# A change to a kernel

A Trainium2 kernel in Tile. Each change is traced through the code before it is run; then its result is given, and at the end why.

## The inputs

From the reference program:

~~~python
D_MODEL = 1024
BATCH = 1
SEQ = 256
DEPTH = 2
GRID_W = 64
CTX_LEN = 256
D_CONV = 512
CONV_K = 31
D_SSD = 512
SSD_HEADDIM = 64
SSD_HEADS = D_SSD // SSD_HEADDIM
SSD_GROUPS = 2
SSD_STATE = 128
SSD_CONV_K = 5
SSD_CHUNK = 128
D_BC = SSD_GROUPS * SSD_STATE
D_XBC = D_SSD + 2 * D_BC
D_MIX = D_CONV + D_SSD
D_IN = 2 * D_CONV + D_SSD + D_XBC + 2 * SSD_HEADS
MOE_GROUPS = 4
MOE_PER_GROUP = 4
N_EXPERTS = MOE_GROUPS * MOE_PER_GROUP
MOE_TOPK = 2
EXPERT_FF = 256
RMS_EPS = 1e-6
LN_EPS = 1e-5
DEPTH_2 = 4
CHUNK = 64
N_MIXERS = 3
EPS = 1e-6
N_FOX = (DEPTH_2 + 2) // 3
N_S5 = (DEPTH_2 + 1) // 3
N_POOL = DEPTH_2 // 3
FOX_HEADS = 16
FOX_HEAD_DIM = D_MODEL // FOX_HEADS
Q_BLOCK = 128
FOX_IN = 3 * D_MODEL + FOX_HEADS
FORGET_BIAS_CENTER = 3.0
S5_GROUP = 16
S5_GROUPS = D_MODEL // S5_GROUP
S5_STATE = 64
S5_DT_MIN = 1e-3
S5_DT_MAX = 1e-1
POOL_WINDOWS = (2, 4, 8, 16)
POOL_GROUPS = len(POOL_WINDOWS)
POOL_WIDTH = D_MODEL // POOL_GROUPS
F32 = jnp.float32
def setup_inputs(seed=0):
    out = dict(first_inputs(seed))
    for name, value in second_inputs(seed + 1).items():
        if name != "x":
            out[name + "_2"] = value
    return out
def setup_inputs(seed=0):
    import zlib
    import numpy as np
    out = dict(_drawn_inputs(seed))
    spreads = {}
    factors = {'g_mix': 3.019,
     'conv_ln_g': 5.606,
     'conv_ln_b': 5.427,
     'ssd_conv_b': 7.797,
     'd_skip': 64.0,
     'ssd_norm_g': 8.363,
     'b_router_group': 39.857,
     'b_router_expert': 27.828,
     's5_a_re_2': 64.0,
     's5_b_re_2': 2.92,
     's5_b_im_2': 2.849,
     's5_c_re_2': 2.9,
     's5_c_im_2': 2.858,
     'pool_b_2': 8.0,
     'g_ffn': 4.906,
     'conv_b': 2.727}
    for name, (base, spread) in spreads.items():
        noise = np.random.default_rng([zlib.crc32(name.encode()), seed]).standard_normal(out[name].shape)
        drawn = base * np.exp(spread * noise) if base else spread * noise
        out[name] = jnp.asarray(drawn.astype(out[name].dtype))
    for name, factor in factors.items():
        out[name] = (out[name] * factor).astype(out[name].dtype)
    return out
~~~

## The kernel

This version passes the check below. Parts that the changes do not touch are left out, as marked.

~~~python
from contextlib import ExitStack
import concourse.bass as bass
import concourse.tile as tile
from concourse import mybir
from concourse._compat import with_exitstack
F32 = mybir.dt.float32
F32R = mybir.dt.float32r
I32 = mybir.dt.int32
BF16 = mybir.dt.bfloat16
AF = mybir.ActivationFunctionType
ALU = mybir.AluOpType
AX = mybir.AxisListType
PSUM = bass.MemoryType.PSUM
P = 128
D = 1024
KC = D // P
T = 256
# ... lines 18 to 22 left out
N_EXP = 16
class Net:
    def __init__(self, ctx, tc, inp, out):
# ... lines 26 to 28 left out
        self.dp = ctx.enter_context(tc.tile_pool(name="scratch", bufs=1, space=bass.MemoryType.DRAM))
# ... lines 30 to 32 left out
    def mm3(self, out, wh, wl, xh, xl, start, stop):
        self.mm(out, wh, xh, start, False)
        self.mm(out, wh, xl, False, False)
        self.mm(out, wl, xh, False, stop)
    def split(self, hi, lo, src, lo_eng=None):
        self.nc.scalar.activation(hi, src, AF.Copy)
        (lo_eng or self.nc.vector).tensor_tensor(lo, src, hi.bitcast(F32), op=ALU.subtract)
    def wpool(self, c, raw, w):
        self.wp = c.enter_context(self.tc.tile_pool(name="weights", bufs=1))
        self.wbufs = raw, w
    def raw(self, src, a, n):
        r = self.wp.tile([P, a, n], F32, name="raw", tag="raw", bufs=self.wbufs[0])
        self.nc.sync.dma_start(r, src)
        return r
    def piece(self, src, shape, lo_eng=None, pool=None):
        p, n = pool or (self.wp, self.wbufs[1])
        wh = p.tile([P] + shape, F32R, name="wh", tag="wh", bufs=n)
        wl = p.tile([P] + shape, F32R, name="wl", tag="wl", bufs=n)
        self.split(wh, wl, src, lo_eng)
        return wh, wl
# ... lines 53 to 92 left out
    def rstd(self, r, ps, n, eps=0):
        self.nc.scalar.activation(r, ps, AF.Sqrt, bias=self.eps[:, eps:eps + 1], scale=1.0 / n)
# ... lines 95 to 113 left out
                    self.tmp = c2.enter_context(tc.tile_pool(name="tmp", bufs=1))
# ... lines 115 to 158 left out
    def ada(self, l):
# ... lines 160 to 162 left out
        raw = [None]
        def prep(u):
            g, half, q = u // 4, u // 2 % 2, u % 2
            if q == 0:
                raw[0] = self.raw(w[:, 4 * half:4 * half + 4, 512 * g:512 * g + 512], 4, 512)
            r = raw[0][:, 2 * q:2 * q + 2]
            return r if l else self.piece(r, [2, 512], nc.gpsimd if u >= 16 or u % 3 == 1 else None)
        def turn(b, a0, a1):
            pv = self.PV[l]
            pt = self.pm.tile([P, 4, P], F32, name="adat", tag=self.mmtag)
            for j in range(4):
                nc.tensor.transpose(pt[:, j], rows[:, j], self.ident)
            pt = pt.rearrange("p j (a r) -> p a j r", r=32)
            o = AD[:, 16 * b:16 * b + 16].rearrange("p (a j) s -> p a j s", j=4)
            for a in range(a0, a1):
                nc.vector.tensor_tensor(o[:, a], pt[:, a, :, 0:2], pv["b_ada"][:, 16 * b + 4 * a:16 * b + 4 * a + 4, None].to_broadcast([P, 4, 2]), op=ALU.add)
            if l == 0:
                nc.vector.tensor_tensor(o, o, pt[:, :, :, 2:4], op=ALU.add)
            if b != 1 and a0 == 0:
                n, at, gn = (0, 8, "g_mix") if b == 0 else (1, 32, "g_ffn")
                nc.vector.scalar_tensor_tensor(A[:, n], AD[:, at:at + 8], 1.0, pv[gn][:, :, None].to_broadcast([P, 8, 2]),
                                               op0=ALU.add, op1=ALU.mult)
        ready = ps = None
        for u in range(48):
            cur = ready or prep(u)
# ... lines 188 to 191 left out
            for kk in range(2):
                k = 2 * (u % 4) + kk
                if l:
                    self.mm(ps[0:2], self.sc2[:, k], cur[:, kk], k == 0, k == 7)
                else:
                    self.mm(ps, self.sc4[:, k], cur[0][:, kk], k == 0, False)
                    self.mm(ps, self.sc4[:, k], cur[1][:, kk], False, k == 7)
            if u % 4 == 3:
                a, n = u // 4 % 4, 2 if l else 4
                nc.scalar.activation(rows[32 * a:32 * a + n], ps[0:n].rearrange("p (j n) -> p j n", j=4), AF.Copy)
            if u == 39 and l:
                self.turns.append((turn, 2, 0, 2))
            elif u % 16 == 15:
                self.turns.append((turn, u // 16, 2 if u == 47 and l else 0, 4))
# ... lines 206 to 210 left out
    def fill(self, n, hold=False):
        for m in range(n):
            self.hold = hold and m == n - 1
            for g in self.adag:
                if next(g, self) is not self:
# ... lines 216 to 227 left out
    def ssq_end(self):
        r = self.rs1 = self.rsn[:, :self.ssn * T]
        self.nc.scalar.activation(r, self.ssq, AF.Sqrt, bias=self.eps[:, 0:1], scale=1.0 / D)
        self.nc.vector.reciprocal(r, r)
    def modulated(self, l, which, streams, out_f=None, each=None, xs=None):
# ... lines 233 to 236 left out
        for k in range(KC):
            t = self.tmp.tile([P, n], F32, name="nrm", tag="t2", bufs=self.t2b)
            f = self.tmp.tile([P, n], F32, name="nrmf", tag="t2", bufs=self.t2b) if out_f is None else out_f[:, k, :n]
            for s in range(streams):
                sl = slice(s * T, s * T + T)
                shift, scale = self.vec(l, 3 * which, k, s), self.A[l][:, which, k, s:s + 1]
                (nc.gpsimd if s else nc.vector).tensor_tensor(t[:, sl], self.hs[s][:, k], r[:, sl], op=ALU.mult)
                if s:
                    nc.scalar.activation(f[:, sl], t[:, sl], AF.Identity, bias=shift, scale=scale)
                else:
                    nc.vector.tensor_scalar(f[:, sl], t[:, sl], scale, shift, op0=ALU.mult, op1=ALU.add)
# ... lines 248 to 253 left out
    def mixer(self, l):
        nc, i = self.nc, self.i
        last = l == 1
        NS = 1 if last else 2
        NX = T * NS
        win = i["w_in"][l].rearrange("(k p) n -> p k n", p=P)
        wdr = self.raw(i[f"vec{l}"][:, VEC:VEC + KC * 16].rearrange("p (k n) -> p k n", k=KC), KC, 16)
        wd = self.wp.tile([P, KC, 32], F32R, name="wd32", tag="wh", bufs=self.wbufs[1])
        self.split(wd[:, :, 0:16], wd[:, :, 16:32], wdr)
        rug = [self.raw(win[:, :, at:at + 256], KC, 256) for at in (0, 512)]
        w0 = [self.piece(r[:, :, 0:P], [KC, P]) for r in rug]
        p0 = [self.pm.tile([P, NX], F32, name="proj", tag="mm") for _ in range(2)]
        pt = self.pm.tile([32, 4 * P], F32, name="tmw", tag="mm")
        def first(k, xh, xl):
            self.mm(pt, wd[:, k], xh[:, k], k == 0, False)
            self.mm(pt, wd[:, k], xl[:, k], False, k == KC - 1)
            for q in range(2):
                self.mm3(p0[q], w0[q][0][:, k], w0[q][1][:, k], xh[:, k, :NX], xl[:, k, :NX], k == 0, k == KC - 1)
# ... lines 272 to 276 left out
        bc = lambda t: t[:, None, :].to_broadcast([P, 4, 16])
# ... lines 278 to 280 left out
        nc.vector.tensor_tensor(dt, pd[:, :, 0:16], bc(pv["dtb"]), op=ALU.add)
        nc.vector.tensor_tensor(dt, dt, pd[:, :, 16:32], op=ALU.add)
        self.softplus(dt, dt, [4, 16])
        nc.vector.tensor_tensor(dta, dt, bc(a), op=ALU.mult)
        l0 = [True] + 35 * [False]
        def proj(wh, wl, n):
            ps = self.pm.tile([P, n], F32, name="proj", tag="mm")
            for k in range(KC):
                if k in (2, 6) and not last:
                    self.fill(1, l0.pop())
                self.mm3(ps, wh[:, k], wl[:, k], xh[:, k, :n], xl[:, k, :n], k == 0, k == KC - 1)
# ... lines 292 to 294 left out
        def conv(n):
            while n and convs:
                if next(convs[0], self) is self:
# ... lines 298 to 302 left out
        for c in range(4):
            b = c % 2
            if c == 2:
                rug = [self.raw(win[:, :, at:at + 256], KC, 256) for at in (256, 768)]
            pu, pg = p0 if c == 0 else [proj(*self.piece(r[:, :, b * P:b * P + P], [KC, P], nc.gpsimd if False else None), NX) for q, r in enumerate(rug)]
# ... lines 308 to 312 left out
        for a in range(4):
            r = self.raw(win[:, :, 1536 + 256 * a:1792 + 256 * a], KC, 256)
            for b in range(2):
                c = 2 * a + b
                ns = 1 if last and c >= 6 else 2
                ps = proj(*self.piece(r[:, :, b * P:b * P + P], [KC, P], nc.gpsimd if last else None), ns * T)
# ... lines 319 to 322 left out
        for a in range(2):
            r = self.raw(win[:, :, 1024 + 256 * a:1280 + 256 * a], KC, 256)
            for b in range(2):
                ps = proj(*self.piece(r[:, :, b * P:b * P + P], [KC, P], nc.gpsimd if last else None), NX)
# ... lines 327 to 344 left out
        ws, ps = {}, {}
        def wout(m, k0, k1):
            if k0 == 0:
                if m % 2 == 0:
                    ws["raw"] = self.raw(wo[:, :, P * m:P * m + 256], KC, 256)
                ws[m] = self.piece(ws["raw"][:, :, m % 2 * P:m % 2 * P + P], [KC, P])
                ps[m] = self.pm.tile([P, NX], F32, name="wout", tag="mm")
            for k in range(k0, k1):
                self.mm3(ps[m], ws[m][0][:, k], ws[m][1][:, k], mh[:, k, :NX], ml[:, k, :NX], k == 0, k == KC - 1)
# ... lines 354 to 380 left out
    def softplus(self, out, x, shape, pool=None):
# ... lines 382 to 385 left out
        nc.scalar.activation(e, e, AF.Exp, scale=-1.0)
# ... lines 387 to 443 left out
    def conv5(self, l, c, ps, xbc, ns):
# ... lines 445 to 448 left out
        nc.scalar.activation(xr[:, :, 2:T + 2], ps.rearrange("p (s t) -> p s t", s=ns), AF.Copy)
# ... lines 450 to 455 left out
    def conv_norm(self, l, cz, NX):
# ... lines 457 to 462 left out
        nc.scalar.activation(mu, pm, AF.Copy, scale=1.0 / 512)
# ... lines 464 to 466 left out
        ps = self.pm.tile([P, NX], F32, name="ssq", tag="mm")
# ... lines 468 to 475 left out
        self.rstd(r, ps, 512, eps=1)
# ... lines 477 to 480 left out
        for c in range(4):
            nc.scalar.activation(cz[:, c, :NX], cz[:, c, :NX], AF.Silu, bias=pv["ln_b"][:, c:c + 1], scale=pv["ln_g"][:, c:c + 1])
    def decays(self, dta, NS):
        nc, tmp, pm = self.nc, self.tmp, self.pm
        def parts(t, src):
            nc.gpsimd.memset(t.bitcast(F32), 0.0)
            nc.scalar.activation(t[0:16], src, AF.Copy)
# ... lines 488 to 509 left out
        for q in range(2):
            nc.scalar.activation(cols[:, q], pc[:, q], AF.Copy, scale=1.0 if q else -1.0)
# ... lines 512 to 520 left out
    def ssd(self, l, xbc, xdt, cz, dt, dta, rows, NS, ssq, conv, cnorm):
        nc, pv, tmp, pm = self.nc, self.PV[l], self.tmp, self.pm
# ... lines 523 to 530 left out
        def states():
            pw = pm.tile([P, 2, 16], F32, name="pw", tag="mm")
            self.mm(pw[:, 0, 0:8], self.GT, dta[:, 2, 0:8], True, False)
            self.mm(pw[:, 0, 0:8], self.ones, dta[:, 3, 0:8], False, False)
            self.mm(pw[:, 1, 0:8], self.GT, dta[:, 3, 0:8], False, False)
            self.mm(pw[:, 0, 8:16], self.LT, dta[:, 2, 8:16], False, False)
            self.mm(pw[:, 1, 8:16], self.LT, dta[:, 3, 8:16], False, False)
            self.mm(pw[:, 1, 8:16], self.ones, dta[:, 2, 8:16], False, True)
            wst = tmp.tile([P, 2, 16], F32, name="wst")
            nc.scalar.activation(wst, pw, AF.Exp)
            nc.vector.tensor_tensor(wst, wst, dt[:, 2:4], op=ALU.mult)
            yield
            for j in (2, 3):
                pt = pm.tile([P, 512], F32, name="ptx", tag="mm")
                js = slice(j * P, j * P + P)
                for c in range(4):
                    nc.tensor.transpose(pt[:, c * P:c * P + P], xbc[:, c, js], self.ident)
                for d in range(2):
                    nc.vector.tensor_tensor(hd(xw[:, j - 2, d]), hd(pt), wst[:, j - 2, 8 * d:8 * d + 8, None].to_broadcast([P, 8, 64]), op=ALU.mult)
                pb = pm.tile([P, 2, P], F32, name="ptb", tag="mm")
                for g in range(2):
                    nc.tensor.transpose(pb[:, g], xbc[:, 4 + g, js], self.ident)
                nc.scalar.activation(bt[:, j - 2], pb, AF.Copy)
                yield
            for d in range(2):
                ph = pm.tile([P, 512], F32, name="ph", tag="mm")
                for g in range(2):
                    gs = slice(g * T, g * T + T)
                    for j in range(2):
                        self.mm(ph[:, gs], bt[:, j, g], xw[:, j, d, gs], j == 0 and g == 0, j == 1)
                nc.scalar.activation(h0[:, d], ph, AF.Copy)
                yield
# ... lines 563 to 572 left out
        def carry(c):
# ... lines 574 to 576 left out
            for e in range(2):
# ... lines 578 to 582 left out
                nc.scalar.activation(eA[hs], pA[hs], AF.Copy)
# ... lines 584 to 611 left out
                pys[s, c] = pm.tile([P, T], F32, name="py", tag="mm")
# ... lines 613 to 623 left out
        live, n, before = [], 0, states()
# ... lines 625 to 627 left out
        while todo or live or later:
            if todo:
                live.insert(0, head(n, *todo.pop(0)))
            live = [g for g in live if next(g, self) is not self]
            while sums:
                sums.pop(0)()
            if next(before, self) is self and later:
# ... lines 635 to 653 left out
    def moe_dram(self, c, NT):
        dr = self.dr = c.enter_context(self.tc.tile_pool(name="edram", bufs=1, space=bass.MemoryType.DRAM))
        self.yd = dr.tile([2 * NT, D], F32, name="yd")
        self.ods = dr.tile([NT, N_EXP], I32, name="od"), dr.tile([NT, N_EXP], F32, name="wd")
        return dr
    def zero_rows(self):
# ... lines 660 to 662 left out
        for a in range(8):
            self.nc.gpsimd.dma_start(y[a], z[:, None, :].to_broadcast([P, D // T, T]))
# ... lines 665 to 668 left out
    def moe0(self, cap):
        nc, tc = self.nc, self.tc
        NS, NT, TC = 2, 2 * T, 4
        with ExitStack() as c2:
            self.t2b = 3
            tmp = self.tmp = c2.enter_context(tc.tile_pool(name="etmp", bufs=1))
            td = self.dr.tile([NT, D], F32, name="td")
            pe = self.pm = c2.enter_context(tc.tile_pool(name="pe", bufs=1, space=PSUM))
            self.mmtag, self.pxb = "py", 2
            ws = self.moe_weights(0)
# ... lines 679 to 682 left out
            early = [self.raw(w[0], KC, 256) for w in ws[:2]]
# ... lines 684 to 690 left out
            xy = self.b16("xy", F32, [P, 4, D])
# ... lines 692 to 699 left out
            def weighted(e):
                wcol = self.slot[3][2][:cap, e % 4:e % 4 + 1]
                def put(py):
                    py = py.rearrange("p a b -> p (a b)")
                    if e % 2 == 0:
                        hl[e // 2] = self.b16("yhl", F32R, [P, 2, 2, D])
                    y = hl[e // 2][:, e % 2]
                    nc.scalar.activation(y[:cap, 0], py[:cap], AF.Copy, scale=wcol)
                    nc.vector.scalar_tensor_tensor(y[:cap, 1], py[:cap], wcol, y[:cap, 0].bitcast(F32), op0=ALU.mult, op1=ALU.subtract)
                return put
            def residual(m, s, ps, last=False):
# ... lines 711 to 713 left out
                else:
                    t = tmp.tile([P, T], F32, name="res", tag="t2", bufs=self.t2b)
                    nc.scalar.activation(t, ps, AF.Copy, scale=self.vec(0, 5, m, s))
                    nc.gpsimd.tensor_tensor(o, o, t, op=ALU.add)
            def written(s):
                y = self.yd.rearrange("(j p k) d -> j p k d", p=P, k=2)
                for j in range(2):
                    nc.sync.dma_start(yt[:, j], y[2 * s + j])
                    for b in range(2):
                        bs = slice(512 * b, 512 * b + 512)
                        nc.gpsimd.tensor_tensor(yt[:, j, 0, bs], yt[:, j, 0, bs], yt[:, j, 1, bs], op=ALU.add)
            def added(e0):
                for m in range(KC):
# ... lines 727 to 730 left out
                    for j in range(2 if e0 == 12 else 0):
                        self.mm(px[:, T + j * P:T + j * P + P], yt[:, j, 0, m * P:m * P + P], self.ident, False, True)
# ... lines 733 to 735 left out
            pend = None
            for e in range(N_EXP + 1):
                if e < N_EXP:
                    if e == 0:
                        with tc.issue_after(self.placed.ins):
                            self.fill(1)
                        next(slots)
                    gather(e)
                    if e == 0:
                        with tc.issue_after(self.slotted.ins):
                            self.fill(1, True)
                        next(slots)
                        over = self.overflow(cap, TC, r, tmp, pe)
                        yt = self.b16("yt", F32, [P, 2, 2, D])
                    if e % 4 == 1:
                        next(slots, None)
                    gh, gl = self.gathered(xy[:, e % 2], gt[:, e % 2], cap, pe)
# ... lines 753 to 759 stand in the diff
                                    (yt[:, 0].rearrange("p k d -> p (k d)"), *(gt[:, 1, q].rearrange("p k n -> p (k n)") for q in range(2))))
                pend = self.expert_step(cur if e < N_EXP else None, pend, e == 0)
                if e == 10:
                    self.one_hots(cap, NT, tmp)
                if e == 13:
                    written(0)
                if e == 14:
                    for m in range(KC):
                        px = pe.tile([P, T], F32, name="px", tag="px", bufs=2)
                        for j in range(2):
                            nc.tensor.transpose(px[:, j * P:j * P + P], yt[:, j, 0, m * P:m * P + P], self.ident)
                        residual(m, 0, px)
                    written(1)
                if e == 16:
                    for _ in added(12):
                        pass
            self.ssq, self.ssn = pe.tile([P, NT], F32, name="ssq", tag="gu", bufs=2), NS
# ... lines 777 to 793 left out
    def expert_step(self, cur, pend, begun):
        for g in (cur, pend, cur, pend)[begun:]:
            if g is not None:
                next(g, None)
        return cur
    def overflowed(self, over, TC, NT, xh, xl, ws, tmp, pe, y, raw):
        nc, tc = self.nc, self.tc
        od, wd = self.ods
        with tc.If(over > 0):
            with tc.For_i(0, N_EXP, 1) as e:
# ... lines 804 to 807 left out
                one = [a[bass.ds(e, 1)].rearrange("a p k f -> p (a k) f") for a in ws]
                for j in range(TC):
                    js = slice(j * P, j * P + P)
                    for _ in self.expert(xh[:, :, js], xl[:, :, js], P, one, tmp, pe,
                                         self.scattered(y(j), P, wc[:, j:j + 1], oc[:, j:j + 1], NT), raw):
                        pass
    def moe1(self, cap):
        nc, tc = self.nc, self.tc
        NT, TC, G = T, 2, 4
        with ExitStack() as c2, ExitStack() as c3:
# ... lines 818 to 831 left out
            ws = self.moe_weights(1)
            y0 = tmp.tile([P, D], F32, name="y", tag="y", bufs=2)
# ... lines 834 to 859 left out
            def turned(e):
# ... lines 861 to 865 left out
                nc.scalar.activation(o[:cap], pt[:cap], AF.Copy)
# ... lines 867 to 872 left out
            rare = tmp.tile([P, 2 * D], F32, name="raw0"), tmp.tile([P, D], F32R, name="wh0"), tmp.tile([P, D], F32R, name="wl0")
            acc, ohts = [], []
            def added(e):
                wcol = self.slot[3][2][:cap, e % 4:e % 4 + 1]
                def put(py):
                    py = py.rearrange("p a b -> p (a b)")
                    y = self.b8("yhl").rearrange("p k t -> p (k t)").rearrange("p (a d) -> p a d", a=2)
                    nc.scalar.activation(y[:cap, 0], py[:cap], AF.Copy, scale=wcol)
                    nc.vector.scalar_tensor_tensor(y[:cap, 1], py[:cap], wcol, y[:cap, 0].bitcast(F32), op0=ALU.mult, op1=ALU.subtract)
                    def part(m):
                        for q in range(2):
                            self.mm(acc[m], y[:cap, q, m * P:m * P + P], ohts[e % 4][:cap], e == 12 and q == 0 and m % 2 == 0, e == 15 and q == 1)
                    if e < 15:
                        for m in range(KC):
                            part(m)
                    else:
                        self.tail(acc, part, tmp, pe)
                return put
            pend = None
            for e in range(N_EXP + 1):
                if e < N_EXP:
                    g, n = divmod(e, G)
# ... lines 895 to 897 left out
                    if e < 12:
                        _, sidx, wcol, _, _ = self.slot[g]
                        q = slice(n, n + 1)
                        put = self.scattered(tmp.tile([P, D], F32, name="y", tag="y", bufs=2), cap, wcol[:, q], sidx[:, q], NT)
                    else:
                        put = added(e)
                    es = slice(n * cap, n * cap + cap)
                    cur = self.expert(gts[g][:, 0, :, es], gts[g][:, 1, :, es], cap, [w[e] for w in ws], tmp, pe, put)
                if e == 0:
                    next(cur)
                    self.overflowed(over, TC, NT, xh, xl, ws, tmp, pe, lambda j: tmp.tile([P, D], F32, name="y", tag="y", bufs=2), rare)
# ... lines 909 to 913 left out
                pend = self.expert_step(cur if e < N_EXP else None, pend, e == 0)
# ... lines 915 to 920 left out
                if e == 13:
                    y = self.yd.rearrange("(j p k) d -> j p k d", p=P, k=2)
                    yt = []
                    for j in range(TC):
                        yt.append(self.b8("yt", F32).rearrange("p k t -> p (k t)").rearrange("p (k d) -> p k d", k=2))
                        nc.scalar.dma_start(yt[j], y[j])
                        for b in range(2):
                            bs = slice(512 * b, 512 * b + 512)
                            nc.gpsimd.tensor_tensor(yt[j][:, 0, bs], yt[j][:, 0, bs], yt[j][:, 1, bs], op=ALU.add)
                if e == 14:
                    for j in range(TC):
                        for m in range(KC):
                            self.mm(acc[m][:, j * P:j * P + P], yt[j][:, 0, m * P:m * P + P], self.ident, False, False)
    def tail(self, acc, part, tmp, pe):
# ... lines 935 to 938 left out
        for m in range(KC):
            part(m)
# ... lines 941 to 943 left out
            nc.scalar.activation(self.gh[:, m], x, AF.Copy, scale=g)
            nc.vector.scalar_tensor_tensor(self.gl[:, m], x, g, self.gh[:, m].bitcast(F32), op0=ALU.mult, op1=ALU.subtract)
# ... lines 946 to 948 left out
            nc.scalar.activation(s2, x, AF.Square, scale=V["g1"][:, m:m + 1])
            self.mm(ssq[:, 0], self.ones, s1, m == 0, False)
            self.mm(ssq[:, 1], self.ones, s2, False, m == KC - 1)
        nc.scalar.activation(self.rs1, ssq[:, 0], AF.Identity, bias=self.eps[:, 0:1], scale=1.0 / D)
        r = self.rs = self.rsn[:, T:]
        nc.scalar.activation(r, self.rs1, AF.Copy, scale=EPS)
        nc.vector.scalar_tensor_tensor(r, ssq[:, 1], 1.0 / D, r, op0=ALU.mult, op1=ALU.add)
# ... lines 956 to 958 left out
    def scattered(self, y, n, wcol, sidx, NT):
        nc = self.nc
        def put(py):
            nc.scalar.activation(y[:n], py[:n].rearrange("p a b -> p (a b)"), AF.Copy, scale=wcol[:n])
            nc.gpsimd.indirect_dma_start(out=self.yd, out_offset=bass.IndirectOffsetOnAxis(ap=sidx[:n], axis=0), in_=y[:n], in_offset=None,
                                         bounds_check=2 * NT - 1, oob_is_err=False)
        return put
    def gathered(self, t, o, cap, pe):
        nc = self.nc
        gh, gl = o[:, 0], o[:, 1]
        for b in range(2):
# ... lines 970 to 974 left out
            self.split(gh[:, s, :cap], gl[:, s, :cap], px[:, :, :cap])
        return [gh[:, :, :cap], gl[:, :, :cap]]
    def expert(self, xh, xl, n, ws, tmp, pe, put, rare=None, early=None, spare=None):
        nc = self.nc
        def raw(w, a, b):
            if rare is None:
                return self.raw(w, a, b)
            r = rare[0].rearrange("p (a b) -> p a b", a=a)
            nc.sync.dma_start(r, w)
            return r
        def piece(src, shape):
            if rare is None:
                return self.piece(src, shape)
            h, l = (r.rearrange("p (a b) -> p a b", b=shape[-1]) if len(shape) > 1 else r for r in rare[1:])
            self.split(h, l, src)
            return h, l
        bank = dict(tag="px", bufs=self.pxb) if rare else {}
        gu = pe.tile([P, 2, 256], F32, name="gu", **(bank or dict(tag="gu", bufs=2)))
        rs, ready = early or [None, None], {}
        part = lambda q, b: piece(rs[q][:, 4 * b:4 * b + 4], [4, 256])
        for q in range(2):
            if spare is not None:
                rs[q] = spare[:, q].rearrange("p a (b n) -> p (a b) n", n=256)
                nc.sync.dma_start(rs[q], ws[q])
            rs[q] = rs[q] or raw(ws[q], KC, 256)
            for b in range(2):
                wh, wl = ready.pop((q, b), None) or part(q, b)
                for kk in range(4):
                    k = 4 * b + kk
                    self.mm(gu[:n, q], xh[:, k], wh[:, kk], k == 0 and q == 0, False)
                    self.mm(gu[:n, q], xh[:, k], wl[:, kk], False, False)
                    self.mm(gu[:n, q], xl[:, k], wh[:, kk], False, k == KC - 1)
            if q == 0:
                if early:
                    ready = {(1, b): part(1, b) for b in range(2)}
                yield
        hid = tmp.tile([P, 256], F32, name="hid", tag="hid" if rare is None else "t2", bufs=2 if rare is None else self.t2b)
# ... lines 1012 to 1014 left out
        ph = pe.tile([P, 2, P], F32, name="ph", **(bank or dict(tag="ph", bufs=1)))
# ... lines 1016 to 1021 left out
        rd = raw(ws[2], 2, D)
        py = pe.tile([P, 2, 512], F32, name="py", bufs=1)
        for f in range(2):
            wh, wl = piece(rd[:, f], [D])
            for q in range(2):
                qs = slice(512 * q, 512 * q + 512)
                self.mm(py[:n, q], hh[:, f, :n], wh[:, qs], f == 0, False)
                self.mm(py[:n, q], hh[:, f, :n], wl[:, qs], False, False)
                self.mm(py[:n, q], hl[:, f, :n], wh[:, qs], False, f == 1)
        put(py)
# ... lines 1032 to 1045 left out
    def router_weights(self, l):
        nc, i = self.nc, self.i
        wr = self.raw(i[f"vec{l}"][:, VEC + KC * 16:].rearrange("p (k n) -> p k n", k=KC), KC, 20)
# ... lines 1049 to 1051 left out
    def routed(self, l, NS, f, rows, tmp, pr, nf, xs):
        nc = self.nc
        TC, NT = 2 * NS, NS * T
# ... lines 1055 to 1074 left out
    def route(self, TC, lg, tmp, pr):
# ... lines 1076 to 1080 left out
        tt = lambda o, a, b, op: nc.vector.tensor_tensor(o, a, b, op=op)
# ... lines 1082 to 1084 left out
        rest = t16("p2")
        nc.vector.scalar_tensor_tensor(rest, o1, -1e30, e, op0=ALU.mult, op1=ALU.add)
        _, o2 = self.first_max(rest, "u", tmp, [TC, 4, 4])
# ... lines 1088 to 1119 left out
    def slots(self, cap, TC, r, tmp, pr):
# ... lines 1121 to 1137 left out
        for g in range(4):
# ... lines 1139 to 1144 left out
            if TC == 2:
                nc.scalar.activation(oh, ohr, AF.Copy)
# ... lines 1147 to 1167 left out
            if g == 0:
                yield
                weights()
                rest = tmp.tile([P, TC, N_EXP], F32, name="rest", tag="t2", bufs=self.t2b)
                nc.vector.tensor_copy(c[:, :, :, 4], comb)
                nc.vector.tensor_tensor(rest, comb, c[:, :, :, 4], op=ALU.subtract)
                nc.vector.tensor_copy(c[:, :, :, 5], rest)
                nc.vector.tensor_tensor(rest, rest, c[:, :, :, 5], op=ALU.subtract)
                nc.vector.tensor_copy(c[:, :, :, 6], rest)
# ... lines 1177 to 1187 left out
        nc.vector.tensor_scalar(o, place, float(cap), None, op0=ALU.is_gt)
# ... lines 1189 to 1229 left out
    def bank(self, shape, dt=F32):
        return self.pm.tile(shape, dt, name="mm", tag="mm", bufs=8)
    def acc(self):
        b = [self.bank([P, 2, T]) for _ in range(KC // 2)]
# ... lines 1234 to 1249 left out
    def rstd2(self, ps):
        r = self.tmp.tile([P, T], F32, name="rstd", tag="rstd", bufs=2)
        self.nc.scalar.activation(r, ps, AF.Sqrt, bias=self.eps[:, 0:1], scale=1.0 / D)
        self.nc.vector.reciprocal(r, r)
        return r
    def prep_begin(self, g):
        self.g = g
        if g is not None:
            self.gh, self.gl = self.b8("gh"), self.b8("gl")
    def prep(self, k):
        nc = self.nc
        x = self.x[:, k]
        if self.g is not None:
            s = self.g[:, k:k + 1]
            nc.scalar.activation(self.gh[:, k], x, AF.Copy, scale=s)
            nc.vector.scalar_tensor_tensor(self.gl[:, k], x, s, self.gh[:, k].bitcast(F32), op0=ALU.mult, op1=ALU.subtract)
# ... lines 1266 to 1273 left out
    def prep_end(self):
        self.rs = None
    def norm(self):
        if self.rs is None:
            ps = self.bank([P, T])
            for q in range(2):
                self.mm(ps, self.ones, self.sq[q], q == 0, q == 1)
            self.rs = self.rstd2(ps)
        return self.rs
    def ffn(self, l, gnext, lag=3, each=None, aside=None):
# ... lines 1284 to 1287 left out
        gh, gl = self.gh, self.gl
        acc = self.acc()
        with self.tc.tile_pool(name="ffn", bufs=1) as fp:
            left = self.ffn_body(fp, w, wd, n, acc, gh, gl, lag, aside)
# ... lines 1292 to 1305 left out
    def ffn_body(self, fp, w, wd, n, acc, gh, gl, lag, aside):
        nc = self.nc
        downs = []
        for c in range(n // 2):
            r = [self.raw(w[:, :, q * n * P + 256 * c:q * n * P + 256 * c + 256], KC, 256) for q in range(2)]
            rd = self.raw(wd[:, 2 * c:2 * c + 2], 2, D)
            for s in range(2):
                f = 2 * c + s
                gu = self.bank([P, 2, T])
                for q in range(2):
                    wh, wl = self.piece(r[q][:, :, s * P:s * P + P], [KC, P])
                    for k in range(KC):
                        self.mm3(gu[:, q], wh[:, k], wl[:, k], gh[:, k], gl[:, k], k == 0 and q == 0, k == KC - 1)
                        if k == 3:
                            rs = self.norm()
                t = fp.tile([P, 2, T], F32, name="ft", tag="ft", bufs=2)
                nc.vector.tensor_tensor(t, gu, rs[:, None, :].to_broadcast([P, 2, T]), op=ALU.mult)
                nc.scalar.activation(t[:, 0], t[:, 0], AF.Silu)
                a = fp.tile([P, T], F32, name="fa", tag="fa", bufs=1)
                nc.vector.tensor_tensor(a, t[:, 0], t[:, 1], op=ALU.mult)
                ah = fp.tile([P, T], F32R, name="fh", tag="fh", bufs=lag)
                al = fp.tile([P, T], F32R, name="fl", tag="fl", bufs=lag)
                self.split(ah, al, a)
                if downs and f <= n - lag:
                    q = downs.pop(0)
                    for m in range(KC):
                        self.ffn_down(acc, m, *q)
                downs.append((f, n - 1, *self.piece(rd[:, s], [D], pool=(fp, lag)), ah, al))
                if aside:
                    aside()
        return downs
# ... lines 1337 to 1343 stand in the diff
            m, q = divmod(c, nw)
            if c not in open_:
                if m % 2 == 0:
                    raws[q] = self.raw(ws[q][:, :, m * P:m * P + 256], KC, 256)
                open_[c] = [*self.piece(raws[q][:, :, m % 2 * P:m % 2 * P + P], [KC, P]), self.bank([P, T])]
            wh, wl, ps = open_[c]
# ... lines 1350 to 1360 stand in the diff
            for c in range(nw * m, nw * m + nw):
                part(c, 7 if c < 3 else 0, KC)
            emit(m, [open_.pop(nw * m + q)[2] for q in range(nw)])
    def fox(self, j, gnext, aside=None):
        with self.tc.tile_pool(name="fox", bufs=1) as fp:
            oh, ol, rest = self.fox_body(j, fp, aside or (lambda: None))
            self.prep_begin(gnext)
            def emit(m, ps):
                self.nc.vector.tensor_tensor(self.x[:, m], self.x[:, m], ps[0], op=ALU.add)
                self.prep(m)
            self.linear([self.i["fox_w_out_2"][j].rearrange("(k p) n -> p k n", p=P)], oh, ol, emit, rest)
            self.prep_end()
    def fox_body(self, j, fp, aside):
        nc, i = self.nc, self.i
        w = i["fox_w_in_2"][j].rearrange("(k p) n -> p k n", p=P)
        gh, gl = self.gh, self.gl
        t = lambda n, shape, bufs=2, dt=F32: fp.tile(shape, dt, name=n, tag="fox_" + n, bufs=bufs)
        wfh, wfl = self.piece(self.raw(i["fox_f"][:, j].rearrange("p (k n) -> p k n", k=KC), KC, 16), [KC, 16])
        pf = self.bank([16, T])
        for k in range(KC):
            self.mm3(pf, wfh[:, k], wfl[:, k], gh[:, k], gl[:, k], k == 0, k == KC - 1)
        rs = self.norm()
        f = t("f", [16, T], 1)
        nc.vector.tensor_tensor(f, pf, rs[0:16], op=ALU.mult)
# ... lines 1385 to 1393 left out
        v = t("v", [P, 2, D], 1)
        for b in range(4):
            r = self.raw(w[:, :, 2 * D + 256 * b:2 * D + 256 * b + 256], KC, 256)
            pv = self.bank([P, 2, 256])
            for h in range(2):
                wh, wl = self.piece(r[:, 4 * h:4 * h + 4], [4, 256])
                aside()
                for kk in range(4):
                    k = 4 * h + kk
                    for q in range(2):
                        qs = slice(q * P, q * P + P)
                        self.mm(pv[:, q], gh[:, k, qs], wh[:, kk], k == 0 and q == 0, False)
                        self.mm(pv[:, q], gh[:, k, qs], wl[:, kk], False, False)
                        self.mm(pv[:, q], gl[:, k, qs], wh[:, kk], False, k == KC - 1)
            if b == 0:
                rcol = t("rcol", [P, 2], 1)
                pr = self.bank([P, 2, P])
                for q in range(2):
                    nc.tensor.transpose(pr[:, q], rs[:, q * P:q * P + P], self.ident)
                nc.vector.tensor_copy(rcol, pr[:, :, 0])
            for q in range(2):
                nc.scalar.activation(v[:, q, 256 * b:256 * b + 256], pv[:, q], AF.Copy, scale=rcol[:, q:q + 1])
        oh, ol = self.b8("oh"), self.b8("ol")
        pend = iter(())
        for a in range(4):
            rq = self.raw(w[:, :, 256 * a:256 * a + 256], KC, 256)
            rk = self.raw(w[:, :, D + 256 * a:D + 256 * a + 256], KC, 256)
            for b in range(2):
                qk = t("qk", [P, 2, T])
                for q, (raw, sc) in enumerate(((rq, 0.125), (rk, 1.0))):
                    wh, wl = self.piece(raw[:, :, b * P:b * P + P], [KC, P])
                    aside()
                    ps = self.bank([P, T])
                    for k in range(KC):
                        self.mm3(ps, wh[:, k], wl[:, k], gh[:, k], gl[:, k], k == 0, k == KC - 1)
                    nc.vector.scalar_tensor_tensor(qk[:, q], ps, sc, rs, op0=ALU.mult, op1=ALU.mult)
# ... lines 1430 to 1435 left out
    def heads(self, c, qk, v, c48, oh, ol, t):
        nc = self.nc
        ps = []
        for e in range(2):
            h = 2 * c + e
            es = slice(64 * e, 64 * e + 64)
            L = self.bank([P, 3, P])
# ... lines 1443 to 1460 left out
        for e in range(2):
            pT = self.bank([P, 3, P])
# ... lines 1463 to 1468 left out
        po = self.bank([P, T])
# ... lines 1470 to 1503 left out
    def pool_layer(self, ffn, g, gnext):
        with self.tc.tile_pool(name="cnt", bufs=1) as ct:
            steps = self.bands(ct)
            xh, xl = (ct.tile([P, 2, D], F32R, name=n) for n in ("pxh", "pxl"))
            def each(m):
                px = self.bank([P, 2, P])
# ... lines 1510 to 1515 left out
            with self.tc.tile_pool(name="pool", bufs=1) as fp:
                self.pool_body(g, gnext, fp, xh, xl)
    def pool_body(self, g, gnext, fp, xh, xl):
# ... lines 1519 to 1521 left out
        ps = self.bank([P, 2])
# ... lines 1523 to 1526 left out
        self.rstd(r, ps, D)
        bh, bl = (t(n, [P, 2, 4, T], 1, F32R) for n in ("bh", "bl"))
        for j in range(2):
            ts = slice(0, P + 16) if j == 0 else slice(P, T)
            rest = slice(P + 16, T) if j == 0 else slice(0, P)
            for b in (bh, bl):
                nc.gpsimd.memset(b[:, j, :, rest].bitcast(F32), 0.0)
            o = self.band[:, j, :, ts]
            nc.scalar.activation(bh[:, j, :, ts], o, AF.Copy, scale=r[:, j:j + 1])
            nc.vector.scalar_tensor_tensor(bl[:, j, :, ts], o, r[:, j:j + 1], bh[:, j, :, ts].bitcast(F32), op0=ALU.mult, op1=ALU.subtract)
        self.prep_begin(gnext)
        def window(gi):
            dm = t("dm", [P, 2, T], 3)
            dh, dl = t("dh", [P, 2, T], 3, F32R), t("dl", [P, 2, T], 3, F32R)
            for q in range(2):
                k = 2 * gi + q
                ks = slice(k * P, k * P + P)
                ps = self.bank([P, T])
                for j in range(2):
                    self.mm3(ps, xh[:, j, ks], xl[:, j, ks], bh[:, j, gi], bl[:, j, gi], j == 0, j == 1)
                nc.vector.scalar_tensor_tensor(dm[:, q], ps, g[:, k:k + 1], self.ic[:, gi], op0=ALU.mult, op1=ALU.mult)
                self.split(dh[:, q], dl[:, q], dm[:, q])
            raw = self.raw(wp[gi].rearrange("(k p) n -> p k n", p=P), 2, 256)
            return dh, dl, *self.piece(raw, [2, 256])
        ahead = [window(0)]
        for gi in range(4):
            if gi + 1 < 4:
                ahead.append(window(gi + 1))
            dh, dl, wh, wl = ahead.pop(0)
            for q in range(2):
                m = 2 * gi + q
                ps = self.bank([P, T])
                for k in range(2):
                    ms = slice(q * P, q * P + P)
                    self.mm3(ps, wh[:, k, ms], wl[:, k, ms], dh[:, k], dl[:, k], k == 0, k == 1)
                nc.vector.scalar_tensor_tensor(x[:, m], ps, self.V["ps"][:, m:m + 1], x[:, m], op0=ALU.mult, op1=ALU.add)
                self.prep(m)
        self.prep_end()
    def s5_setup(self):
        nc, i = self.nc, self.i
        v = nc.vector
        NS = 32
# ... lines 1569 to 1582 left out
        zi, thl, k1 = tt(), tt(), tt()
# ... lines 1584 to 1591 left out
        yield from self.reduce(zi, k1)
# ... lines 1593 to 1603 left out
        for q in range(2):
# ... lines 1605 to 1607 left out
            bc = lambda t: t[:, :, None].to_broadcast([P, NS, 16])
            v.tensor_tensor(ang, bc(thh), nb, op=ALU.mult)
            yield
            yield from self.reduce(ang, kk)
            v.tensor_tensor(lo, bc(thl), nb, op=ALU.mult)
# ... lines 1613 to 1645 left out
        self.bcd = self.dp.tile([KC, P, 9, P], F32, name="bcd")
# ... lines 1647 to 1650 left out
        def store(t, q):
            self.tc.keep_in_program_order(nc.gpsimd.dma_start(self.bcd.rearrange("m p q n -> q p m n")[q], t))
        def turned(dst, pad, scale):
            for m in range(0, KC, 4):
                ps = self.bank([P, 4, P])
                for b in range(4):
                    nc.tensor.transpose(ps[:, b], pad[:, m + b], self.ident)
                nc.scalar.activation(dst[:, m:m + 4], ps, AF.Copy, scale=scale)
# ... lines 1659 to 1681 left out
        ps = self.bank([P, KC, 32])
# ... lines 1683 to 1689 left out
        for a in range(4):
            r = slice(32 * a, 32 * a + 32)
            nc.scalar.activation(cb[r, :, r], ps[r], AF.Copy)
# ... lines 1693 to 1715 left out
    def s5_table(self, sp, su):
        nc = self.nc
        NS = 32
# ... lines 1719 to 1722 left out
        tt = lambda *a, **k: keep(g.tensor_tensor(*a, **k))
# ... lines 1724 to 1759 left out
    def s5(self, st, gnext):
# ... lines 1761 to 1763 left out
        yh, yl = self.b8("yh"), self.b8("yl")
        ys, us, bcs = {}, {}, {}
        live = []
        halves = lambda a: a.rearrange("p (k j) -> p j k", j=2)
        def state(m, a):
            s = 4 * m + a
            r = slice(32 * a, 32 * a + 32)
            tab, bc, u = self.tab[:, s], bcs[m], us[m]
            bu = self.bank([P, 2, P])
            for q in range(2):
                for j in range(2):
                    self.mm(bu[:, q], bc[r, 2 * j + q], u[r, j], q == 0 and j == 0, q == 1 and j == 1)
            A, B, Z = t("A", [P, 2, P], 3), t("B", [P, 2, P], 3), t("Z", [P, 2, P], 2)
            nc.vector.tensor_tensor(A, bu, tab, op=ALU.mult)
            nc.vector.tensor_tensor(B[:, 0], bu[:, 0], tab[:, 1], op=ALU.mult)
            nc.vector.tensor_tensor(B[:, 1], bu[:, 1], tab[:, 0], op=ALU.mult)
            nc.gpsimd.tensor_tensor(Z[:, 0], A[:, 0], A[:, 1], op=ALU.add)
            nc.gpsimd.tensor_tensor(Z[:, 1], B[:, 1], B[:, 0], op=ALU.subtract)
            yield
            rr = self.s5r[:, s:s + 1].to_broadcast([P, P])
            for q in range(2):
                nc.vector.tensor_tensor_scan(Z[:, q], rr, Z[:, q], 0.0, ALU.mult, ALU.add)
            A, B = t("A", [P, 2, P], 3), t("B", [P, 2, P], 3)
            nc.vector.tensor_tensor(A, Z, tab, op=ALU.mult)
            nc.gpsimd.tensor_tensor(B[:, 0], Z[:, 0], tab[:, 1], op=ALU.mult)
            nc.gpsimd.tensor_tensor(B[:, 1], Z[:, 1], tab[:, 0], op=ALU.mult)
            yield
            if a == 0:
                ys[m] = self.bank([P, 2, P])
            y = ys[m]
            self.mm(y[r, 0], bc[:, 8, r], u[:, 0], True, False)
            for n, (q, v) in enumerate(((0, A[:, 0]), (2, A[:, 1]), (1, B[:, 0]), (1, B[:, 1]))):
                odd, even = ((4, 6), (5, 7), (9, 10))[q]
                self.mm(y[r, 1], bc[:, odd, r], v, False, n == 3)
                self.mm(y[r, 0, 1:], bc[:, even, r], v[:, 0:P - 1], False, n == 3)
            if a == 3:
                yy = t("yy", [P, T])
                nc.vector.scalar_tensor_tensor(halves(yy), u, self.V["d"][:, m:m + 1], y, op0=ALU.mult, op1=ALU.add)
                nc.scalar.activation(yy, yy, AF.Gelu_apprx_tanh)
# ... lines 1803 to 1835 stand in the diff
            g = t("g", [P, T])
            nc.scalar.activation(g, ps[1], AF.Sigmoid)
            nc.vector.tensor_tensor(g, ps[0], g, op=ALU.mult)
# ... lines 1839 to 1845 stand in the diff
        out = []
        def each(m):
            y = self.tmp.tile([P, T], F32, name="finy", tag="rstd", bufs=2)
            nc.scalar.activation(y, self.x[:, m], AF.Copy, scale=self.V["final"][:, m:m + 1])
            if m % 4 == 0:
                out.append([self.bank([P, 4, P]) for _ in range(2)])
            for j in range(2):
                nc.tensor.transpose(out[m // 4][j][:, m % 4], y[:, j * P:j * P + P], self.ident)
        self.ffn(3, None, each=each)
        ps = self.bank([P, 2])
        for j in range(2):
            for q in range(2):
                self.mm(ps[:, j:j + 1], self.sq[q][:, j * P:j * P + P], self.ones[:, 0:1], j == 0 and q == 0, j == 1 and q == 1)
        r = self.tmp.tile([P, 2], F32, name="rcol")
        self.rstd(r, ps, D)
        o = self.b8("fin", F32).rearrange("p k t -> p (k t)").rearrange("p (j h n) -> p j h n", j=2, h=2)
        dst = self.out.rearrange("a (j p) (h n) -> j p (a h) n", p=P, h=2)
        for j in range(2):
            for h in range(2):
                ps = out[h][j].rearrange("p a b -> p (a b)")
                if h:
                    nc.scalar.activation(o[:, j, h], ps, AF.Copy, scale=r[:, j:j + 1])
# ... lines 1868 to 1875 left out
def layout(inputs):
# ... lines 1877 to 1899 left out
    new["fox_f"] = np.stack([chunks(m[:, 3 * D:]) for m in a["fox_w_in_2"]], axis=1)
# ... lines 1901 to 1912 left out
def kernel(**inputs):
# ... lines 1914 to 1920 left out
    out = nc.dram_tensor("out", (1, T, D), F32, kind="ExternalOutput").ap()
# ... lines 1922 to 1925 left out
~~~

## The check

Each version is built for the chip and then run in the instruction-level simulator with its race detector on. The run must end, and the outputs must be finite and agree with the reference within bounds. A version can fail by a data race, a semaphore race, a deadlock, NaN or inf, wrong values, a read of memory that it has not written, or a refusal by the build. The simulator fills memory that was never written with NaN and refuses most reads of bytes that still belong to an earlier tile. Tile gives a tile its slot at its first write; tiles of one tag take their slots in the order in which the code first writes them, while other ready work may be reordered; a deadlock over slots is found when the kernel is built.

## Change 1, to the kernel above

~~~diff
--- before.py
+++ after.py
@@ -753,7 +753,7 @@
                     _, sidx, wcol, _, _ = self.slot[e // 4]
                     q = slice(e % 4, e % 4 + 1)
                     put = self.scattered(xy[:, 2 + e % 2], cap, wcol[:, q], sidx[:, q], NT) if e < 12 else weighted(e)
-                    cur = self.expert(gh, gl, cap, [w[e] for w in ws], tmp, pe, put, early=None if e else early, spare=yt if 0 < e < 12 and e % 2 == 0 else None)
+                    cur = self.expert(gh, gl, cap, [w[e] for w in ws], tmp, pe, put, early=None if e else early, spare=yt if 0 < e < 12 and e % 2 else None)
                 if e == 0:
                     next(cur)
                     self.overflowed(over, TC, NT, xh, xl, ws, tmp, pe, lambda j: xy[:, 2 + j % 2],
@@ -1337,7 +1337,7 @@
     def ffn_down(self, acc, m, f, last, dh, dl, ah, al):
         ms = slice(m * P, m * P + P)
         self.mm3(acc[m], dh[:, ms], dl[:, ms], ah, al, f == 0 and m % 2 == 0, f == last)
-    def linear(self, ws, src_h, src_l, emit, rest):
+    def linear(self, ws, src_h, src_l, emit, rest, plan=((0, 0, 7), (1, 0, 7), None, (2, 0, 3), None, (2, 3, 7))):
         nw = len(ws)
         raws, open_ = [None] * nw, {}
         def part(c, k0, k1):
@@ -1350,11 +1350,11 @@
             for k in range(k0, k1):
                 self.mm3(ps, wh[:, k], wl[:, k], src_h[:, k], src_l[:, k], k == 0, k == KC - 1)
         rest = iter(rest)
-        for c, k0, k1 in ((0, 0, 7), (1, 0, 7), (None, 0, 0), (2, 0, 3), (None, 0, 0), (2, 3, 7)):
-            if c is None:
+        for p in plan:
+            if p is None:
                 next(rest, None)
             else:
-                part(c, k0, k1)
+                part(*p)
         for _ in rest:
             pass
         for m in range(ws[0].shape[2] // P):
@@ -1803,33 +1803,28 @@
                 self.split(yh[:, m], yl[:, m], yy)
         def turn(*new):
             live[:] = [g for g in [*new, *live] if next(g, self) is not self]
-        raw = [None]
-        def part(m):
+        raw = None
+        for m in range(KC):
             if m % 2 == 0:
-                raw[0] = self.raw(w[:, :, P * m:P * m + 256], KC, 256)
-            return self.piece(raw[0][:, :, m % 2 * P:m % 2 * P + P], [KC, P])
-        ahead = part(0)
-        for m in range(KC + 1):
-            if m < KC:
-                wh, wl = ahead
-                ahead = part(m + 1) if m + 1 < KC else None
-                us[m] = t("u", [P, 2, P], 3)
-                bcs[m] = t("bc", [P, 11, P], 2)
-                nc.sync.dma_start(bcs[m][:, 0:9], self.bcd[m])
-                for q in range(2):
-                    nc.scalar.activation(bcs[m][:, 9 + q], bcs[m][:, 4 + 2 * q], AF.Copy, scale=-1.0)
-                ps = self.bank([P, T])
+                raw = self.raw(w[:, :, P * m:P * m + 256], KC, 256)
+            wh, wl = self.piece(raw[:, :, m % 2 * P:m % 2 * P + P], [KC, P])
+            us[m] = t("u", [P, 2, P], 4)
+            bcs[m] = t("bc", [P, 11, P], 3)
+            nc.sync.dma_start(bcs[m][:, 0:9], self.bcd[m])
+            for q in range(2):
+                nc.scalar.activation(bcs[m][:, 9 + q], bcs[m][:, 4 + 2 * q], AF.Copy, scale=-1.0)
+            ps = self.bank([P, T])
             for a in range(4):
-                if m < KC:
-                    for k in (2 * a, 2 * a + 1):
-                        self.mm3(ps, wh[:, k], wl[:, k], self.gh[:, k], self.gl[:, k], k == 0, k == KC - 1)
-                    rs = self.norm()
-                if m:
-                    turn(state(m - 1, a))
-            if m < KC:
-                nc.vector.tensor_tensor(us[m], halves(ps), halves(rs), op=ALU.mult)
+                for k in (2 * a, 2 * a + 1):
+                    self.mm3(ps, wh[:, k], wl[:, k], self.gh[:, k], self.gl[:, k], k == 0, k == KC - 1)
+                rs = self.norm()
+                if 4 * m + a >= 8:
+                    turn(state(*divmod(4 * m + a - 8, 4)))
+            nc.vector.tensor_tensor(us[m], halves(ps), halves(rs), op=ALU.mult)
         wg = i["s5_w_glu_2"][0].rearrange("(k p) n -> p k n", p=P)
-        def drain():
+        def states():
+            for s in range(4 * KC - 8, 4 * KC):
+                yield turn(state(*divmod(s, 4)))
             while live:
                 yield turn()
         def emit(m, ps):
@@ -1839,7 +1834,7 @@
             nc.vector.tensor_tensor(self.x[:, m], self.x[:, m], g, op=ALU.add)
             self.prep(m)
         self.prep_begin(gnext)
-        self.linear([wg[:, :, q * D:q * D + D] for q in range(2)], yh, yl, emit, drain())
+        self.linear([wg[:, :, q * D:q * D + D] for q in range(2)], yh, yl, emit, states(), (None, (0, 0, 2), None, (0, 2, 4), None, (0, 4, 5), None, (1, 0, 2), None, (1, 2, 4), None, (1, 4, 5), (2, 0, 1), None, (2, 1, 3), None, (2, 3, 5), (0, 5, 6), None, (0, 6, 7), (1, 5, 7), None, (2, 5, 7)))
         self.prep_end()
     def last(self):
         nc = self.nc
~~~

### Trace

1. The hunks in order.
 - moe0: `spare=yt` goes to odd e (1, 3, 5, 7, 9, 11) in place of even e (2 to 10). It touches tile `yt`, the `raw` ring and the sync queue.
 - `linear`: a new parameter `plan`, and the loop `for p in plan` replaces the fixed tuple. It touches the open banks, `wh`/`wl`, and the reads of `src_h`.
 - s5 main loop: the one-ahead weight piece is removed, `u` goes from 3 to 4 buffers and `bc` from 2 to 3, and states lag by 8 turns instead of 4.
 - s5 tail: `states()` replaces `drain()`, and `linear` gets a plan of its own.

2. Spare, shapes and first users. `yt` is `[P, 2, 2, D]` F32. `spare[:, q].rearrange("p a (b n) -> p (a b) n", n=256)` yields [P, 8, 256], the shape of `raw(ws[q], KC, 256)`. `yt` is created at e == 0, before expert 1 is built, so the name exists. The branch `rs[q] = rs[q] or raw(...)` skips the ring, since `rs[q]` is set. `early` is given only for e == 0, so the two never meet.

3. Does expert 1 overwrite `yt` while the overflow block still uses `yt[:, 0]` as its `rare[0]`? The block is traced at e == 0 by `self.overflowed(...)`, after `next(cur)`. Expert 1's DMA is traced at `expert_step` for e == 1. Both go through the same tile, so Tile puts the later write behind the earlier reads. Closed by that order.

4. Does expert 11 collide with `written(0)`? Its gate and up reads sit in its q loops. The steps for e = 11 and, as `pend`, for e = 12 are traced before `if e == 13: written(0)`. That DMA into `yt[:, j]` is a later write to a tracked tile and waits for those readers. Between odd experts, say 1 and 3, the DMA for 3 waits for the pieces of 1. Those need nothing that comes later on the sync queue. `one_hots` at e == 10 is left out, but its arguments `(cap, NT, tmp)` do not include `yt`, and `yt` already lived from e = 0 to e = 16.

5. `linear` with the default plan. The entries `(0,0,7)`, `(1,0,7)`, `None`, `(2,0,3)`, `None`, `(2,3,7)` repeat the old tuple, with None in place of `(None, 0, 0)`. `part(*p)` unpacks three integers. The fox call therefore traces the same instructions.

6. s5: when is each state advanced? `state` has two yields, so it takes three steps. `turn(new)` steps the new state first and then the live ones. Calling the turn that starts state s "turn s", state s does its step 1 in turn s, step 2 in turn s+1 and step 3 in turn s+2. Loop index 4m+a runs turn 4m+a-8. At m = 2, a = 0 that is state (0,0). At m = 7, a = 3 it is turn 23, state (5,3). `states()` supplies turns 24 to 31 and then `while live`. Turn 32 ends state 30, turn 33 ends state 31, and `live` is empty. That makes ten yields.

7. Are the inputs of the states there? State (0,0) reads `us[0]`, written at the end of trip m = 0, and `bcs[0]`, loaded in trip 0; it starts in trip 2. State (5,3) starts in trip 7 and `us[5]` was written in trip 5. States of m = 6 and 7 run after the loop, with `us[7]` written at its end. Closed.

8. `u` slots. `us[m]` is last read by step 3 of state (m,3), in turn 4m+5, at loop index 4m+13: trip m+3, a = 1. `us[m+3]` is first written at the end of trip m+3, after that read. Three tiles overlap in code order, and four slots are given.

9. `bc` slots. `bcs[m+3]` is written at the top of trip m+3, yet `bcs[m]` is still read in that trip, at a = 0 and a = 1. Four tiles overlap in code order with three slots. Does this deadlock? With m = 0, the DMA into `bcs[3]` must wait for turns 4 and 5 of trip 3.
 - Turn 4 starts state (1,0), reading `bcs[1]` and `us[1]`, both done. Turn 5 does the y matmuls of (0,3) with `bcs[0]`, `us[0]` and A and B from earlier turns.
 - The matmuls of trip 3 need `wh`/`wl` from a raw tile loaded in trip 2, ahead of that DMA.
 - No new sync load comes before a = 1. The raw load for m = 4 is traced later.
 - The two ACT copies into `bcs[3][:, 9 + q]` also wait, but work that is ready may be scheduled ahead of them.
 So nothing that frees `bcs[0]` needs `bcs[3]`. The old form checks this count: `bcs[m-1]` was read until trip m+1, a = 1, with three tiles over two slots. The excess of one is the same. For the last trip `bcs[7]` waits for turn 21 at index 29, in trip 7 itself, before the tail. For an odd later trip such as m = 5 the raw of m = 4 is already loaded. No cycle.

10. Is `yh[:, k]` written before `linear` reads it? `split(yh[:, m], ...)` is in step 3 of (m,3), turn 4m+5: m = 4 in turn 21, 5 in turn 25, 6 in turn 29, 7 in turn 33. The loop ends at turn 23, so k = 0 to 4 exist. By the new plan:
 - turn 24, `(0,0,2)`; 25, `(0,2,4)`; 26, `(0,4,5)`; 27, `(1,0,2)`; 28, `(1,2,4)`. All have k at most 4.
 - turn 29, `(1,4,5)` and `(2,0,1)`; 30, `(2,1,3)`; 31, `(2,3,5)` and `(0,5,6)`. k = 5 was written in turn 25.
 - turn 32, `(0,6,7)` and `(1,5,7)`; 33, `(2,5,7)`. k = 6 was written in turn 29.
 Every read follows its write. k = 7 is read only by `part(c, 7 if c < 3 else 0, KC)`, after `for _ in rest`.

11. Does each chunk get each k once? c = 0: 0-2, 2-4, 4-5, 5-6, 6-7. c = 1: 0-2, 2-4, 4-5, 5-7. c = 2: 0-1, 1-3, 3-5, 5-7. All end at 7, and the last trip adds k = 7 with stop. The first touch of each chunk has k0 = 0, so start is set on the first matmul.

12. PSUM. Chunks 0 to 2 hold three banks, `ys[m]` one (`ys[m]` ends in turn 4m+5, `ys[m+1]` opens in turn 4m+6), and `bu` is read within step 1. That fits `bufs=8`. The interleaved chunks sit in separate banks, so no clear reaches another's sum.

13. Weight slots. Chunks 0, 1 and 2 hold three `wh`/`wl` pairs, as in the old plan. Chunk 2 is m = 1, q = 0 and uses the second half of `raws[0]`, loaded by chunk 0. Chunk 3 opens only after chunks 0 and 1 emit. The loop now keeps one piece fewer alive.

14. SBUF. `u` adds 1,024 bytes and `bc` adds 11 × 128 × 4 = 5,632 bytes, 6,656 per partition in all. The pool behind `t` and the totals are left out, so the sum cannot be formed. This stays a risk of refusal.

15. Weighing. No printed line shows a fault. The riskiest access is the DMA into `bcs[m+3]` with three slots; it is closed by the last readers of `bcs[m]` needing nothing from it. The plan's tightest read, `(0,5,6)`, is closed by `split` in turn 25. The only open point is the 6.5 KiB of SBUF. A pass is expected.

Verdict before the run: it passes the check (chance of passing: 84 in 100).

### Result

The version passed the check.

## Why change 1 passed

A near version read memory that it had not written, or went out of bounds:

~~~text
RuntimeError: Attempt to read data for sbuf tensor yh_14420 (id: 1872) accessed memory that's potentially conflicting with
  - gl_11627 (line 1236, id: 1508)
~~~

From that version to this one:

~~~diff
--- before.py
+++ after.py
@@ -754,5 +754,5 @@
                     q = slice(e % 4, e % 4 + 1)
                     put = self.scattered(xy[:, 2 + e % 2], cap, wcol[:, q], sidx[:, q], NT) if e < 12 else weighted(e)
-                    cur = self.expert(gh, gl, cap, [w[e] for w in ws], tmp, pe, put, early=None if e else early, spare=yt if 0 < e < 12 and e % 2 == 0 else None)
+                    cur = self.expert(gh, gl, cap, [w[e] for w in ws], tmp, pe, put, early=None if e else early, spare=yt if 0 < e < 12 and e % 2 else None)
                 if e == 0:
                     next(cur)
@@ -1835,5 +1835,5 @@
             self.prep(m)
         self.prep_begin(gnext)
-        self.linear([wg[:, :, q * D:q * D + D] for q in range(2)], yh, yl, emit, states(), (None, (0, 0, 3), None, (0, 3, 6), None, (0, 6, 7), (1, 0, 4), None, (1, 4, 7), None, (2, 0, 4), None, (2, 4, 7)))
+        self.linear([wg[:, :, q * D:q * D + D] for q in range(2)], yh, yl, emit, states(), (None, (0, 0, 2), None, (0, 2, 4), None, (0, 4, 5), None, (1, 0, 2), None, (1, 2, 4), None, (1, 4, 5), (2, 0, 1), None, (2, 1, 3), None, (2, 3, 5), (0, 5, 6), None, (0, 6, 7), (1, 5, 7), None, (2, 5, 7)))
         self.prep_end()
     def last(self):
~~~

The easiest place to break is a read of `yh[:, k]` in `linear` before the state that writes it. `self.split(yh[:, m], yl[:, m], yy)` runs in the third step of state (m, 3), which is turn 4m+5. The loop ends at turn 23, so k = 0 to 4 exist by then; k = 5, 6 and 7 are written in turns 25, 29 and 33.

Each `None` in the plan runs one turn, from 24 on. In the passing plan `(0, 0, 2)` to `(1, 4, 5)` read at most k = 4. `(0, 5, 6)` stands after turn 31, `(0, 6, 7)` and `(1, 5, 7)` after turn 32, and `(2, 5, 7)` after turn 33. k = 7 is read only after `for _ in rest`.

The near plan had `(0, 6, 7)` after its third `None`, turn 26, three turns before k = 6 is written; `(1, 4, 7)`, after turn 27, is early too. The message, a read of `yh` against `gl`, fits a slot that still holds `gl` where `yh[:, 6]` is unwritten; the exact reading matmul is likely `(0, 6, 7)`. The rule, that the simulator refuses most reads of bytes that still belong to an earlier tile, comes from the check and the message; the turn numbers come from the code. The `spare` edit does not touch `yh`.

On a chip. No chip run of this version is shown, and a pass in the simulator leaves that open.

The trace in hindsight. The forecast was right. Step 10 decided it: it matched every plan entry with the turn that writes its `yh`.

Step 15 is false in "the plan's tightest read, `(0,5,6)`". That read follows its write by six turns (25 to 31). `(0, 6, 7)` and `(1, 5, 7)` follow the write of k = 6 by three (29 to 32) and are the tightest among the plan's entries.

The pass settles for the checker the SBUF doubt of step 14, whose totals rest on left-out lines, and the slot doubt of step 9. Step 9's escape also rests on ready work being reordered, as the check states. Step 4's word on `one_hots` rests on a left-out body.

To carry over. When a plan interleaves the consumers of an array with the generator steps that fill it, number the turn that writes each index and the turn before each read, and compare them entry by entry.
